# A change to a kernel

A Trainium2 kernel in raw Bass. Each change is traced through the code before it is run; then its result is given, and at the end why.

## The inputs

From the reference program:

~~~python
D_MODEL = 1024
BATCH = 1
SEQ = 256
DEPTH = 2
GRID_W = 64
CTX_LEN = 256
HEAD_DIM = 64
BLOCK = 128
WINDOW = 128
ROPE_BASE = 10000.0
NORM_EPS = 1e-6
NEG_INF = -1e30
N_BRANCH = 4
BRANCH_WIDTH = 256
RW_HEADS = 4
RW_WIDTH = RW_HEADS * HEAD_DIM
RW_DECAY_LORA = 64
RW_AAA_LORA = 64
RW_MV_LORA = 32
RW_GATE_LORA = 128
RW_GN_EPS = 64e-5
SW_HEADS = 4
SW_KV_HEADS = 2
MLA_HEADS = 4
MLA_NOPE = 64
MLA_ROPE = 32
MLA_V = 64
MLA_Q_RANK = 256
MLA_KV_RANK = 128
GA_HEADS = 4
GA_KV_HEADS = 2
D_FF = 3584
N_EXPERTS = 8
TOP_K = 2
D_FF_EXPERT = 3584
MOE_BLOCK = 128
IN_WIDTHS = (4 * RW_WIDTH,
             SW_HEADS * HEAD_DIM, SW_KV_HEADS * HEAD_DIM, SW_KV_HEADS * HEAD_DIM,
             MLA_Q_RANK, MLA_KV_RANK, MLA_ROPE,
             GA_HEADS * HEAD_DIM, GA_KV_HEADS * HEAD_DIM, GA_KV_HEADS * HEAD_DIM,
             N_BRANCH * D_MODEL)
kernel_name = 'hybrid_flow_backbone'
~~~

The reference program's inputs, by name, type and shape:

~~~text
x: float32 [1, 256, 1024]
c: float32 [1, 1024]
ctx: float32 [1, 256, 1024]
c_ctx: float32 [1024]
w_mod: float32 [2, 1024, 6144]
b_mod: float32 [2, 6144]
norm1: float32 [2, 1024]
norm2: float32 [2, 1024]
w_in: float32 [2, 1024, 6560]
w_branch: float32 [2, 4, 256, 1024]
w_out: float32 [2, 1024, 1024]
rw_mu: float32 [2, 2, 1024]
rw_w0: float32 [2, 2, 256]
rw_w1: float32 [2, 2, 256, 64]
rw_w2: float32 [2, 2, 64, 256]
rw_a0: float32 [2, 2, 256]
rw_a1: float32 [2, 2, 256, 64]
rw_a2: float32 [2, 2, 64, 256]
rw_v0: float32 [1, 256]
rw_v1: float32 [1, 256, 32]
rw_v2: float32 [1, 32, 256]
rw_g1: float32 [2, 256, 128]
rw_g2: float32 [2, 128, 256]
rw_k_k: float32 [2, 256]
rw_k_a: float32 [2, 256]
rw_r_k: float32 [2, 256]
rw_ln_w: float32 [2, 256]
rw_ln_b: float32 [2, 256]
sw_sink: float32 [2, 4]
mla_q_norm: float32 [2, 256]
mla_w_uq: float32 [2, 256, 384]
mla_kv_norm: float32 [2, 128]
mla_w_ukv: float32 [2, 128, 512]
ga_q_norm: float32 [2, 64]
ga_k_norm: float32 [2, 64]
ffn_w1: float32 [1, 1024, 3584]
ffn_w3: float32 [1, 1024, 3584]
ffn_w2: float32 [1, 3584, 1024]
moe_router: float32 [1, 1024, 8]
moe_w1: float32 [1, 8, 1024, 3584]
moe_w3: float32 [1, 8, 1024, 3584]
moe_w2: float32 [1, 8, 3584, 1024]
final_norm: float32 [1024]
~~~

## The kernel

This version passes the check below. Parts that the changes do not touch are left out, as marked.

~~~python
import numpy as np
import concourse.bass as bass
from concourse import mybir
from contextlib import ExitStack
P = 128
D = 1024
KD = D // P
CTX = 256
LAT = 256
TOK = CTX + LAT
DEPTH = 2
UW = 2048
UC = UW // KD
# ... lines 14 to 17 left out
NCH = TOK // CH
HD = 64
EXPERTS = 8
FF = 3584
FT = FF // P
# ... lines 23 to 27 left out
MOD_UNITS = 6 * D // UC
# ... lines 29 to 34 left out
for _name, _w in (("c", 8), ("cc", 8), ("b_mod", 96), ("norm1", 16), ("norm2", 16), ("final", 8), ("mu", 32),
                  ("w0", 8), ("a0", 8), ("v0", 2), ("k_k", 4), ("k_a", 4), ("r_k", 4), ("ln_w", 4), ("ln_b", 4),
                  ("mla_q", 4), ("mla_kv", 2), ("ga_q", 2), ("ga_k", 2), ("sink", 8), ("eps", 1), ("eps_kk", 1),
                  ("eps_gn", 1)):
# ... lines 39 to 43 left out
for _name, _w in (("w1", 256), ("a1", 256), ("g1", 256), ("v1", 64), ("w2", 256), ("a2", 256), ("g2", 256),
                  ("v2", 256), ("uq", 768), ("ukv", 512)):
    SM[_name] = _n
    _n += _w
# ... lines 48 to 71 stand in the diff
                    for at, mods, rest in zip(ATTENTION_IN, ATTENTION_MODS,
                                              (MERGE_UNITS + OUT_UNITS + FFN_IN_UNITS + FFN_OUT_UNITS,
                                               MERGE_UNITS + OUT_UNITS)))
assert LAYER_UNITS[1][-1] == DENSE_UNITS - 1
HALVES = [(u, b) for units in LAYER_UNITS for u in units for b in range(2)]
LAYER_END = (2 * len(LAYER_UNITS[0]), len(HALVES))
LAYER_START = (0, LAYER_END[0])
ATT_AT, GATE_AT = 8, 2 * PROJ_UNITS
OUT_AT = GATE_AT + 2 * MERGE_UNITS
FFN_AT = 2 * MIXER_UNITS
# ... lines 82 to 98 left out
ROWS = 43
MT, SG, MTMP = 20, 30, 38
NSQ, NR = 30, 38
# ... lines 102 to 105 left out
        rows, cols = key
        return self.ap[rows, cols.start - CTX:cols.stop - CTX]
class Book:
    def __init__(self, known):
        self.known, self.marks, self.count, self.known_next = known, {}, {}, {}
    def tick(self, sem, *step):
        self.count[sem.name] = self.count.get(sem.name, 0) + 1
        self.marks[step] = (sem.name, self.count[sem.name])
        return sem, 1
    def same(self, step, other):
        self.marks[other] = self.marks[step]
    def again(self, sem):
        self.count[sem.name] = 0
    def reached(self, sem):
        return self.count.get(sem.name, 0)
def backbone(nc, wstream, small, vecs, consts, router, xin, out, known):
    book = Book(known)
    ALU, ACT, AX = mybir.AluOpType, mybir.ActivationFunctionType, mybir.AxisListType
    ctx = ExitStack()
    with ctx:
# ... lines 126 to 133 left out
        xT = sb("xT", [P, KD, TOK])
        hT_at = nc.sbuf_base
        hT = sb("hT", [P, KD, TOK])
# ... lines 137 to 140 left out
        vec = sb("vec", [P, NVEC])
        cn = sb("cn", [P, NCN])
        csil = sb("csil", [P, KD, 32])
        modT = sb("modT", [P, DEPTH, 48, 2])
        gain = sb("gain", [P, DEPTH, 2, KD, 2])
        mu0 = sb("mu0", [P, KD])
        omka = sb("omka", [P, 2])
        half = sb("half", [P, 2, 2, NCH])
# ... lines 149 to 159 left out
        bank = [ctx.enter_context(nc.psum_tensor(f"bank{i}", [P, TOK], F32)) for i in range(8)]
# ... lines 161 to 163 left out
        x_loaded, vec_loaded, const_loaded = sem("x_loaded"), sem("vec_loaded"), sem("const_loaded")
        small_loaded, router_loaded, out_stored = sem("small_loaded"), sem("router_loaded"), sem("out_stored")
        products = sem("products")
# ... lines 167 to 169 left out
        tick = book.tick
        by_name = {s.name: s for s in (unit_used, products, vectors, scalars, pooled)}
        def done(*step):
            name, value = book.known.get(step, ("products", 1))
            return by_name[name], value
        def T(i, n=1):
            return arena[:, i, :] if n == 1 else arena[:, i:i + n, :]
        def V(name, i=0, n=1):
            return vec[:, VEC[name] + i:VEC[name] + i + n]
        def C(name, n=128, at=0):
            return cn[:, CN[name] + at:CN[name] + at + n]
        def S(name, at=0, n=128):
# ... lines 182 to 212 left out
        def q_blocks(l):
            lat = [(CTX, TOK), (CTX + P, TOK)]
            return lat if l == DEPTH - 1 else lat + [(0, CTX), (P, CTX)]
        def pairs_of(l):
            return [(br, q, nk, i, hs) for br in range(3) for q, nk in q_blocks(l) for i, hs in enumerate(((0, 3), (1, 2)))]
# ... lines 218 to 224 stand in the diff
        norm_jobs = [("mla_q", [CQ, CQ + 1], 256), ("mla_kv", [CKV], 128), ("ga_q", [GAQ], HD), ("ga_q", [GAQ + 1], HD),
                     ("ga_k", [GAK], HD)]
        norm_bank = (6, 7, 4, 5, 6)
        def lo(l):
            return 0 if l < DEPTH - 1 else CTX
# ... lines 230 to 259 left out
        h_low = part("h_low", [P, KD, TOK], hT_at)
        h_parts = {"rwkv": (split_tiles("h_high_rwkv", 16), split_tiles("h_low_rwkv", 24)),
                   "attention": (split_tiles("h_high_attention", 28), split_tiles("h_low_attention", 36)),
                   "gates": (split_tiles("h_high_gates", 8), h_low),
                   "ffn": (split_tiles("h_high_ffn", 30), h_low)}
# ... lines 265 to 267 left out
        hid_high, hid_low = split_tiles("hid_high", 38, 4), split_tiles("hid_low", 0, FT)
# ... lines 269 to 298 left out
        def _(sp):
# ... lines 300 to 311 left out
            for s in range(MOE_RING):
                if s < RING:
                    sp.wait_ge(unit_used, DENSE_UNITS - (DENSE_UNITS - 1 - s) % RING)
                else:
                    sp.wait_ge(*done("root", ("n2", 1)))
# ... lines 317 to 323 left out
            def load(first, j, q):
                s = q % MOE_RING
                sp.wait_ge(moe_used, j * MOE_UNITS + ((EXPERTS + 1) * MOE_UNITS + q - MOE_RING + 1))
                sp.dma_start(moe_slot(s)[0], wstream[first + q]).then_inc(moe_loaded[s], 16)
# ... lines 328 to 330 left out
            first = first_unit(0)
            for q in range(AHEAD):
                load(first, 0, q)
            with sp.If(again > 0):
                with sp.Fori(0, again) as j:
                    first = first_unit(j)
                    for q in range(AHEAD, MOE_UNITS):
                        load(first, j, q)
                    first = first_unit(j + 1)
                    for q in range(AHEAD):
                        load(first, j + 1, q)
            for k in (0, KD // 2):
                sp.wait_ge(*done("final", k + KD // 2 - 1))
                sp.dma_start(out[:, k:k + KD // 2, :], hT[:, k:k + KD // 2, CTX:TOK]).then_inc(out_stored, 16)
            sp.wait_ge(out_stored, 32)
        @block.tensor
        def _(pe):
            def mm(o, lhsT, rhs, first=True, last=True):
                return nc.tensor.matmul(o, lhsT, rhs, start=first, stop=last)
            def three(o, left, right, first, last):
                mm(o, left[0], right[0], first, False)
                mm(o, left[0], right[1], False, False)
                return mm(o, left[1], right[0], False, last)
            half = [0]
            def next_half():
                j = half[0]
                half[0] += 1
                u, cols = half_at(j)
                pe.wait_ge(*done("weights low", j))
                return j, wh[:, j % 4, :], ring_low[:, u % RING, cols]
            def half_done(ins, j, *step):
                u, _ = half_at(j)
                ins.then_inc(*tick(unit_used if j % 2 else products, *step))
                book.same(step, ("used", j))
            def project(o, w, stage, l, cols, width=P):
                high, low = h_parts[stage]
                for k in range(KD):
                    pe.wait_ge(*done("h low", stage, l, k))
# ... lines 369 to 371 left out
            def mod_row(l, m, b):
                u = MOD_AT[l, m]
                pe.wait_ge(unit_loaded[u % RING], 16 * (u // RING + 1))
                w = ring[:, u % RING, :]
                for k in range(KD):
                    g = k % 4
# ... lines 378 to 402 stand in the diff
                    ins = mm(bank[b][:, cols], C("ones"), T(NSQ + k)[:, cols], k == 0, k == KD - 1)
                if KD - 1 in some:
                    ins.then_inc(*tick(products, "mean square", tag))
            def rwkv_in(l):
                for t in range(8):
                    j, *w = next_half()
                    if t >= 4:
                        pe.wait_ge(*done("f0", l, t - 4))
# ... lines 411 to 416 stand in the diff
                    for k in range(2):
                        ins = mm(bank[n][0:wid, :], S(name, k * wid, wid), T(Z_ + k), k == 0, k == 1)
# ... lines 419 to 427 left out
                for j in range(2):
                    pe.wait_ge(*done("kk square", l, j))
                    mm(bank[j][:], C("heads"), T(TMP_ + j)).then_inc(*tick(products, "kk sum", l, j))
# ... lines 431 to 457 left out
            def carry_u0(l, m):
# ... lines 459 to 461 left out
                else:
                    pe.wait_ge(*done("group end", l, m - 1))
# ... lines 464 to 601 left out
            def attention_in(l):
# ... lines 603 to 663 left out
                both = []
                def values(b):
# ... lines 666 to 669 left out
                    high, low = h_parts["attention"]
# ... lines 671 to 720 left out
            def attention(l):
                pairs, mods = pairs_of(l), ATTENTION_MODS[l]
# ... lines 723 to 772 left out
                for n in range(steps_of(l)):
                    if n < len(pairs):
                        scores(n)
                    if n < len(mods):
                        if n:
                            pe.wait_ge(*done("mod", *mods[n - 1]))
                        mod_row(*mods[n], 7)
                    if 3 <= n < len(pairs) + 3:
                        head(n - 3)
# ... lines 782 to 788 stand in the diff
                for cp in range(4):
                    for i in range(8):
                        j, *w = next_half()
# ... lines 792 to 794 left out
                        elif n == 0:
                            pe.wait_ge(*done("head out", l, last, 1))
                        half_done(project(bank[n % 4][:, cols], w, "gates", l, cols), j, "gate product", l, n)
                    both = [next_half() for _ in range(2)]
                    for i in range(8):
# ... lines 800 to 803 left out
                        for k in range(2):
                            y = i // 2 * 2 + k
                            at = slice(y * P, (y + 1) * P)
                            pe.wait_ge(*done("y low", l, y))
# ... lines 808 to 813 left out
                for t in range(KD):
# ... lines 815 to 819 left out
                    for k in range(KD):
                        at = slice(k * P, (k + 1) * P)
                        pe.wait_ge(*done("m low", l, k))
# ... lines 823 to 828 left out
            def dense_ffn(l):
                for p in range(PAIRS):
                    for part_ in range(2):
                        for c in range(2):
                            t = 2 * p + c
                            j, *w = next_half()
                            if t >= 4:
# ... lines 836 to 853 stand in the diff
            for l in range(DEPTH):
                if l:
                    mean_square(("n1", l), slice(0, TOK))
# ... lines 857 to 883 left out
            mm(bank[6][:, 16:24], C("ones"), picked[:, 1, :], False, True).then_inc(*tick(products, "ranks"))
# ... lines 885 to 894 left out
            def expert_pass(i):
                def three(o, left, cols, q, first, last):
                    high, low = moe_high(q), moe_slot(q)[1]
                    mm(o, left[0], high[:, cols], first, False)
                    mm(o, left[0], low[:, cols], False, False)
                    return mm(o, left[1], high[:, cols], False, last)
                book.again(moe_used)
                def turn_hidden(p):
                    pe.wait_ge(*in_pass(i, "hidden", p))
                    pe.wait_ge(*(in_pass(i, "hidden low", p - 2) if p >= 2 else in_pass(i - 1, "hidden low", PAIRS - 2 + p)))
# ... lines 905 to 907 left out
                    ins.then_inc(*tick(e_products, "hidden turned", p))
                def scatter_last(g):
                    if g < 2:
                        pe.wait_ge(*in_pass(i - 1, "y kept", g))
                        pe.wait_ge(*in_pass(i - 1, "gathered low", g))
# ... lines 913 to 915 left out
                for p in range(PAIRS):
                    for b in range(2):
                        q = 2 * p + b
                        pe.wait_ge(*(in_pass(i, "low", q) if q >= AHEAD else in_pass(i - 1, "next low", q)))
                        if q == 0:
                            pe.wait_ge(*in_pass(i - 1, "gathered low", 1))
                        if b == 0:
                            pe.wait_ge(*(in_pass(i, "hidden", p - 2) if p >= 2 else in_pass(i - 1, "hidden", PAIRS - 2 + p)))
# ... lines 924 to 939 left out
                            ins = nc.tensor.transpose(bank[0][:, t * P:(t + 1) * P], pm[:, 1, t, :], C("ident"))
# ... lines 941 to 945 left out
                for q in range(PAIRS):
                    if q == 0:
                        pe.wait_ge(*in_pass(i - 1, "y kept", 0))
                        pe.wait_ge(*in_pass(i - 1, "y kept", 1))
                        pe.wait_ge(*in_pass(i, "hidden low", PAIRS - 2))
                    if q == PAIRS - 1:
                        pe.wait_ge(*in_pass(i, "hidden low", PAIRS - 1))
                    pe.wait_ge(*in_pass(i, "low", 2 * PAIRS + q))
# ... lines 954 to 965 left out
            pe.wait_ge(*done("first picked"))
            for b in range(2):
                gather_tokens(b).then_inc(*tick(products, "first gathered", b))
# ... lines 969 to 976 left out
            pe.wait_ge(*done("last kept", 0))
            pe.wait_ge(*done("last kept", 1))
            for g in range(4):
                if g >= 2:
                    pe.wait_ge(*done("last added", g - 2))
                scatter_rows(g).then_inc(*tick(products, "last scattered", g))
                if g >= 1:
                    mean_square(("final",), slice(CTX, TOK), 2, range(2 * g - 2, 2 * g))
# ... lines 985 to 991 stand in the diff
                act.wait_ge(scalars, book.reached(scalars))
            def root(o, i, scale, eps, *step):
                f(o, i, ACT.Sqrt, scale=scale, bias=eps).then_inc(*tick(scalars, *step))
            def square(tag, k, cols):
                f(T(NSQ + k)[:, cols], xT[:, k, cols], ACT.Square).then_inc(*tick(scalars, "square", tag, k))
# ... lines 997 to 1023 stand in the diff
                    j = split[0]
                    split[0] += 1
                    u, cols = half_at(j)
                    act.wait_ge(unit_loaded[u % RING], 16 * (u // RING + 1))
                    if j >= 4:
                        act.wait_ge(*done("used", j - 4))
# ... lines 1030 to 1068 stand in the diff
                    act.wait_ge(*done("f product", l, t))
                    f(T(t), bank[t % 4][:], ACT.Copy).then_inc(*tick(scalars, "f", l, t))
                    f(T(R_ + t), bank[t % 4][:], ACT.Copy, scale=mu0[:, t:t + 1]).then_inc(*tick(scalars, "f0", l, t))
                    weights_high(min(at + t + 5, at + ATT_AT))
                for n, (name, func, dst) in enumerate((("w1", ACT.Tanh, TH_), ("a1", ACT.Copy, AH_),
                                                       ("g1", ACT.Sigmoid, GH_), ("v1", ACT.Copy, VH_))[:3 + l]):
# ... lines 1075 to 1077 left out
                for j in range(2):
                    act.wait_ge(*done("g product", l, j))
                    if j == 0:
                        act.wait_ge(*done("shift", l, 7))
                    f(T(G_ + j), bank[4 + j][:], ACT.Copy).then_inc(*tick(scalars, "g", l, j))
                if l:
                    for j in range(2):
                        act.wait_ge(*done("v product", l, j))
                        f(T(Q_ + j), bank[6 + j][:], ACT.Sigmoid, bias=V("v0", j)).then_inc(*tick(scalars, "v gate", l, j))
# ... lines 1087 to 1097 left out
                def exps(d, j):
# ... lines 1099 to 1106 left out
                    if j:
                        f(edec[:, d], half[:, d], ACT.Exp).then_inc(*tick(scalars, "chunk decay", l, d))
                for j in range(2):
                    exps(0, j)
                for i in range(2):
                    act.wait_ge(*done("v turned", l, i))
                    f(T(VT_ + i), bank[6 + i][:], ACT.Copy).then_inc(*tick(scalars, "v tokens", l, i))
# ... lines 1114 to 1118 left out
                def solve(n):
                    def copy(o, i, *step):
                        f(o, i, ACT.Copy).then_inc(*tick(scalars, *step, l, n, p))
# ... lines 1122 to 1206 left out
                for h in range(4):
                    act.wait_ge(*done("q up", l, h))
                    f(T(QC + h)[0:96, cols], bank[4 + h][0:96, cols], ACT.Copy).then_inc(*tick(scalars, "q taken", l, h))
                taken(7)
                for h in range(4):
                    act.wait_ge(*done("k up", l, h))
                    f(T(KC + h)[0:HD, :], bank[4 + h][0:HD, :], ACT.Copy).then_inc(*tick(scalars, "k taken", l, h))
# ... lines 1214 to 1218 left out
                for h in range(4):
                    act.wait_ge(*done("roped", l, 4))
                    f(T(KC + h)[HD:96, :], T(KPE)[HD:96, :], ACT.Copy).then_inc(*tick(scalars, "kpe spread", l, h))
# ... lines 1222 to 1227 left out
                for i in range(2):
                    act.wait_ge(*done("v up", l, i))
                    f(T(VC + i), bank[6 + i][:], ACT.Copy).then_inc(*tick(scalars, "v taken", l, i))
                pairs, mods = pairs_of(l), ATTENTION_MODS[l]
# ... lines 1232 to 1245 left out
                def turned(n):
                    nk = pairs[n][2]
                    for s in range(2):
# ... lines 1249 to 1251 left out
                        f(T(PTB + s)[:, 0:nk], bank[4 + s][:, 0:nk], ACT.Copy).then_inc(*tick(scalars, "turned", l, n, s))
                for n in range(steps_of(l)):
# ... lines 1254 to 1260 stand in the diff
                        mod_bias(*mods[n], 7)
                    if n < len(pairs):
                        probs(n)
                    if GATE_AT < weights_due(l, n):
                        weights_high(at + min(weights_due(l, n), GATE_AT + 4))
# ... lines 1266 to 1268 left out
                def y_part(y):
                    act.wait_ge(*(done("branch a", l, y) if y < 2 else done("head out", l, len(pairs) - 1, 1)))
                    f(y_high[y // 4][:, y % 4, cols], T(y)[:, cols], ACT.Copy).then_inc(*tick(scalars, "y high", l, y))
                def m_part(k):
                    act.wait_ge(*done("merged", l, k // 2 * 8 + 6 + k % 2))
                    f(m_high[:, k, cols], T(MT + k)[:, cols], ACT.Copy).then_inc(*tick(scalars, "m high", l, k))
                for n in range(32):
# ... lines 1276 to 1281 left out
                    weights_high(at + GATE_AT + n // 8 * 10 + n % 8 + 5)
                for k in range(KD):
                    m_part(k)
# ... lines 1285 to 1293 stand in the diff
                    for t in range(FT):
                        act.wait_ge(*done("w1", l, t))
                        if t >= 2:
                            act.wait_ge(*done("hidden", l, t - 2))
                        f(T(28 + t % 2), bank[t % 4][:], ACT.Silu).then_inc(*tick(scalars, "silu", l, t))
                        weights_high(at + FFN_AT + t // 2 * 4 + (5 if t % 2 == 0 else 8))
                    for k in range(FT):
                        weights_high(at + DOWN_AT + k + 1)
                        act.wait_ge(*done("hidden", l, k))
                        if k >= 4:
                            act.wait_ge(*done("used", at + DOWN_AT + k - 4))
                        f(hid_high[:, k % 4, :], T(k), ACT.Copy).then_inc(*tick(scalars, "hidden high", l, k))
            for q in range(AHEAD):
                act.wait_ge(moe_loaded[q], 16)
                f(moe_high(q), moe_slot(q)[0], ACT.Copy).then_inc(*tick(scalars, "first high", q))
# ... lines 1309 to 1314 left out
            def expert_pass(i):
                def keep(o, src, after, *name):
                    act.wait_ge(*in_pass(i, *after))
                    f(o, src, ACT.Copy).then_inc(*tick(e_scalars, *name))
                def high(q):
                    act.wait_ge(moe_loaded[q % MOE_RING], i * (16 * MOE_UNITS // MOE_RING) + 16 * (q // MOE_RING + 1))
                    act.wait_ge(*in_pass(i, "spent", q - AHEAD))
                    f(moe_high(q), moe_slot(q)[0], ACT.Copy).then_inc(*tick(e_scalars, "high", q))
                def next_high(q):
                    act.wait_ge(moe_loaded[q], (i + 1) * (16 * MOE_UNITS // MOE_RING) + 16)
                    act.wait_ge(*in_pass(i, "spent", MOE_UNITS - AHEAD + q))
                    f(moe_high(q), moe_slot(q)[0], ACT.Copy).then_inc(*tick(e_scalars, "next high", q))
# ... lines 1327 to 1330 left out
                for p in range(PAIRS):
                    high(2 * p + AHEAD)
                    act.wait_ge(*in_pass(i, "spent", 2 * p + 1))
                    act.wait_ge(*(in_pass(i, "hidden", p - 2) if p >= 2 else in_pass(i - 1, "hidden", PAIRS - 2 + p)))
                    f(gact[:, p % 2, :], bank[3 + p % 2][:, 0:UC], ACT.Silu).then_inc(*tick(e_scalars, "silu", p))
# ... lines 1336 to 1351 left out
                act.wait_ge(*in_pass(i, "next high", AHEAD - 1))
                f(es[:, 3:4], V("eps"), ACT.Copy)
                book.known_next[("pass", e_scalars.name)] = book.reached(e_scalars)
            for b in range(2):
                act.wait_ge(*done("first gathered", b))
                f(xh[:, 4 * b:4 * b + 4, :], bank[b][:].rearrange("p (k t) -> p k t", k=4), ACT.Copy)\
                    .then_inc(*tick(scalars, "first kept", b))
# ... lines 1359 to 1368 left out
            f(dn[:, 3:4], V("eps"), ACT.Copy).then_inc(*tick(scalars, "last kept", 0))
            squares(("final",), slice(CTX, TOK), (1, 2), 2)
        @block.vector
        def _(dve):
            vx = nc.vector
            def own():
                dve.wait_ge(vectors, book.reached(vectors))
            def step(ins, *name):
                ins.then_inc(*tick(vectors, *name))
            fresh = [0]
            def chain(ins):
# ... lines 1380 to 1399 stand in the diff
                    j = split[0]
                    split[0] += 1
                    u, cols = half_at(j)
# ... lines 1403 to 1421 stand in the diff
                    raw = T(t).rearrange("p (s n) -> p s n", s=2)
                    o = T(R_ + t).rearrange("p (s n) -> p s n", s=2)
                    chain(vx.scalar_tensor_tensor(o[:, :, 1:], raw[:, :, :-1], V("mu", 16 * l + t), o[:, :, 1:],
                                                  ALU.mult, ALU.add))
                    step(vx.scalar_tensor_tensor(o[:, :, :-1], raw[:, :, 1:], V("mu", 16 * l + 8 + t), o[:, :, :-1],
                                                 ALU.mult, ALU.add), "shift", l, t)
                    weights_low(min(at + t + 5, at + ATT_AT))
# ... lines 1429 to 1460 left out
                    ins = vx.tensor_tensor_scan(s[:, cc], C("ones"), w[:, cc], 0.0, ALU.mult, ALU.add)
# ... lines 1462 to 1523 left out
            def solve(l, n):
                d, c = groups[n]
                up, low = ("0", "1") if d == 0 else ("1", "0")
# ... lines 1527 to 1541 left out
                    step(vx.tensor_tensor(FG[:, p, 0], DD[:, p, 1], mask("ident"), ALU.add), "F1", l, n, p)
# ... lines 1543 to 1549 left out
                def add(kind, b, at, name):
# ... lines 1551 to 1573 left out
                    step(vx.tensor_tensor(FG[:, p, 1], DD[:, p, 0], mask("ident"), ALU.add), "G1", l, n, p)
# ... lines 1575 to 1646 left out
            def attention(l):
                pairs = pairs_of(l)
                scale = [HD ** -0.5, 96 ** -0.5, HD ** -0.5]
                def both(n):
# ... lines 1651 to 1695 left out
            def merge(l):
# ... lines 1697 to 1699 left out
                for y in range(KD):
                    weights_low(at + GATE_AT + min(y + 4, 8))
                    dve.wait_ge(*done("y high", l, y))
                    step(vx.tensor_tensor(y_low[:, y, cols], T(y)[:, cols], y_high[y // 4][:, y % 4, cols].bitcast(F32),
                                          ALU.subtract), "y low", l, y)
                def m_low_part(k):
                    dve.wait_ge(*done("m high", l, k))
# ... lines 1707 to 1726 left out
                m_low_part(7)
                weights_low(at + OUT_AT + 4)
                for t in range(KD):
# ... lines 1730 to 1742 stand in the diff
                head_norm(l)
                attention_prep(l)
# ... lines 1745 to 1755 stand in the diff
                            weights_low(at + FFN_AT + 2 * t + 6)
                        dve.wait_ge(*done("silu", l, t))
                        dve.wait_ge(*done("w3", l, t))
                        step(vx.tensor_tensor(T(t), T(28 + t % 2), bank[4 + t % 4][:], ALU.mult), "hidden", l, t)
                        weights_low(at + FFN_AT + (2 * t + 7 if t % 2 == 0 else 2 * t + 6))
                    for k in range(FT):
                        weights_low(at + DOWN_AT + k + 1)
                        dve.wait_ge(*done("hidden high", l, k))
                        step(vx.tensor_tensor(hid_low[:, k, :], T(k), hid_high[:, k % 4, :].bitcast(F32), ALU.subtract),
                             "hidden low", l, k)
# ... lines 1766 to 1771 stand in the diff
            chain(ins)
            for n, pick in enumerate((pick1, pick2)):
                chain(vx.reduce_max(top[:, n, :], logit[:], AX.X))
                chain(vx.tensor_tensor(pick[:], logit[:], top[:, n, :].unsqueeze(2).to_broadcast([P, 2, 8]), ALU.is_equal))
                for t in range(2):
                    ins = vx.tensor_tensor_scan(scan8[:, t, :], C("ones", 8), pick[:, t, :], 0.0, ALU.mult, ALU.add)
# ... lines 1778 to 1786 left out
            def rest(q):
                raw, low = moe_slot(q)
# ... lines 1789 to 1791 left out
                    ins = vx.tensor_scalar(pm[:, 0, t, :], C("iota", SLOTS), pass_rank[:, t, bass.ds(e, 1)], None,
                                           ALU.is_equal)
                return ins
            dve.wait_ge(*done("first high", 0))
# ... lines 1796 to 1801 left out
            for q in range(1, AHEAD):
                dve.wait_ge(*done("first high", q))
                rest(q)
            for b in range(2):
                dve.wait_ge(*done("first kept", b))
# ... lines 1807 to 1819 left out
            chain(vx.tensor_tensor_scan(over[:, 1, :], C("ones", 8), over[:, 0, :], 0.0, ALU.mult, ALU.add))
# ... lines 1821 to 1830 left out
                chain(vx.tensor_tensor(over[:, 2, :], over[:, 2, :], C("lane8", 8), ALU.mult))
# ... lines 1832 to 1836 left out
            def expert_pass(i):
                dve.wait_ge(*in_pass(i - 1, "gates turned"))
                for t in range(2):
                    ins = vx.tensor_scalar(pm[:, 1, t, :], C("iota", SLOTS), pass_rank[:, t, bass.ds(i, 1)],
                                           pass_gate[:, t, bass.ds(i, 1)], ALU.is_equal, ALU.mult)
                ins.then_inc(*tick(e_vectors, "gates picked"))
                def low(q):
# ... lines 1844 to 1896 left out
            for g in range(4):
                dve.wait_ge(*done("last scattered", g))
# ... lines 1899 to 1909 left out
def layouts(x, ctx, c, c_ctx, w_mod, b_mod, norm1, norm2, w_in, w_branch, w_out, rw_mu, rw_w0, rw_w1, rw_w2,
# ... lines 1911 to 1949 left out
    def by_rows(m):
        nonlocal n
        for a in range(0, m.shape[0], 2 * P):
            stream[n].reshape(P, 2, D)[:] = m[a:a + 2 * P].reshape(2, P, D).transpose(1, 0, 2)
# ... lines 1954 to 1960 stand in the diff
        modulation(*lm)
    merge(0)
    for a in range(0, FF, UC):
        put(ffn_w1[0].reshape(KD, P, FF)[:, :, a:a + UC])
        put(ffn_w3[0].reshape(KD, P, FF)[:, :, a:a + UC])
# ... lines 1966 to 2011 left out
def constants():
    cn = np.zeros((P, NCN), np.float32)
    def put(name, m):
        cn[:m.shape[0], CN[name]:CN[name] + m.shape[1]] = m
    row, col = np.arange(P)[:, None], np.arange(P)[None, :]
# ... lines 2017 to 2053 left out
    put("iota", np.tile(np.arange(256.0), (P, 1)))
    put("lane8", np.tile(np.arange(8.0), (P, 1)))
# ... lines 2056 to 2072 left out
~~~

## The check

Each version is built for the chip and then run in the instruction-level simulator with its race detector on. The run must end, and the outputs must be finite and agree with the reference within bounds. A version can fail by a data race, a semaphore race, a deadlock, NaN or inf, wrong values, a read of memory that it has not written, or a refusal by the build. The simulator fills memory that was never written with NaN and refuses most reads of bytes that still belong to an earlier tile.

## Change 1, to the kernel above

~~~diff
--- before.py
+++ after.py
@@ -48,24 +48,26 @@
 NSM = _n
 CN = {}
 _n = 0
-for _name, _w in (("ident", 128), ("ones", 128), ("heads", 128), ("rot64", 128), ("rot96", 128), ("tri", 128),
+for _name, _w in (("ones", 128), ("sel", 2), ("ident", 128), ("heads", 128), ("rot64", 128), ("rot96", 128), ("tri", 128),
                   ("cos64", 256), ("sin64", 256), ("cos96", 256), ("sin96", 256), ("band", 512),
                   ("strict0", 128), ("strict1", 128), ("incl0", 128), ("incl1", 128),
-                  ("near0", 128), ("near1", 128), ("far0", 128), ("far1", 128), ("iota", 256), ("lane8", 8), ("sel", 2)):
+                  ("near0", 128), ("near1", 128), ("far0", 128), ("far1", 128), ("iota", 256), ("lane8", 8)):
     CN[_name] = _n
     _n += _w
 NCN = _n
+FIRST_CN = CN["ident"]
 PROJ_UNITS, MERGE_UNITS, OUT_UNITS = 10, 20, 4
 MIXER_UNITS = PROJ_UNITS + MERGE_UNITS + OUT_UNITS
 FFN_IN_UNITS, FFN_OUT_UNITS = 2 * PAIRS, FT // 2
 DENSE_UNITS = 2 * MOD_UNITS + 2 * MIXER_UNITS + FFN_IN_UNITS + FFN_OUT_UNITS
 EARLY_MODS = 2 * D // UC
+EARLY_ORDER = [m for pair in range(EARLY_MODS // 2) for m in (pair, EARLY_MODS // 2 + pair)]
 ATTENTION_MODS = ([(0, m) for m in range(EARLY_MODS, MOD_UNITS)] + [(1, m) for m in range(EARLY_MODS)],
                   [(1, m) for m in range(EARLY_MODS, MOD_UNITS)])
 ATTENTION_IN = [EARLY_MODS + PROJ_UNITS]
 ATTENTION_IN.append(ATTENTION_IN[0] + len(ATTENTION_MODS[0]) + MERGE_UNITS + OUT_UNITS + FFN_IN_UNITS + FFN_OUT_UNITS
                     + PROJ_UNITS)
-MOD_AT = {(0, m): m for m in range(EARLY_MODS)}
+MOD_AT = {(0, m): n for n, m in enumerate(EARLY_ORDER)}
 for _at, _mods in zip(ATTENTION_IN, ATTENTION_MODS):
     MOD_AT.update({lm: _at + n for n, lm in enumerate(_mods)})
 LAYER_UNITS = tuple([at - PROJ_UNITS + u for u in range(PROJ_UNITS)] + [at + len(mods) + u for u in range(rest)]
@@ -218,7 +220,7 @@
         def steps_of(l):
             return max(len(pairs_of(l)) + 3, len(ATTENTION_MODS[l]))
         def weights_due(l, n):
-            return GATE_AT + 2 * (n - len(ATTENTION_MODS[l]) + 3)
+            return GATE_AT + 2 * (n - steps_of(l) + 3)
         rope_jobs = [("qc", 0), ("qc", 1), ("qc", 2), ("qc", 3), ("kpe", 0), ("gaq", 0), ("gaq", 1), ("gak", 0),
                      ("swk", 0), ("swq", 0), ("swq", 1)]
         rope_tile = {"swq": SWQ, "swk": SWK, "gaq": GAQ, "gak": GAK, "qc": QC, "kpe": KPE}
@@ -378,25 +380,25 @@
                     ins = mm(bank[b][32 * g:32 * g + 32, 0:UC], csil[:, k, :], w[:, k * UC:(k + 1) * UC],
                              k < 4, k >= 4)
                 ins.then_inc(*tick(unit_used, "mod row product", l, m))
-            def mod_turn(l, m, b):
+            def mod_turn(l, m, half, b):
                 pe.wait_ge(*done("mod row", l, m))
                 for c in range(2):
-                    at = (m % 2 * 2 + c) * P
+                    at = (half * 2 + c) * P
                     ins = mm(bank[b][:, UC + 2 * c:UC + 2 * c + 2], T(ROWS)[:, at:at + P], C("sel", 2))
                 ins.then_inc(*tick(products, "mod product", l, m))
             def first_modulation():
                 pe.wait_ge(*done("csil rest"))
-                for m in range(EARLY_MODS + 1):
-                    if m < EARLY_MODS:
-                        if m >= 2:
-                            pe.wait_ge(*done("mod row", 0, m - 2))
-                        mod_row(0, m, m % 2)
-                    if m >= 1:
-                        if m >= 3:
-                            pe.wait_ge(*done("mod", 0, m - 3))
-                        mod_turn(0, m - 1, 3 - m % 2)
-                    if 2 <= m < 6:
-                        mean_square(("n1", 0), slice(0, TOK), 4, range(2 * m - 4, 2 * m - 2))
+                for n in range(EARLY_MODS + 1):
+                    if n < EARLY_MODS:
+                        if n >= 2:
+                            pe.wait_ge(*done("mod row", 0, EARLY_ORDER[n - 2]))
+                        mod_row(0, EARLY_ORDER[n], n % 2)
+                    if n >= 1:
+                        if n >= 3:
+                            pe.wait_ge(*done("mod", 0, EARLY_ORDER[n - 3]))
+                        mod_turn(0, EARLY_ORDER[n - 1], (n - 1) % 2, 3 - n % 2)
+                    if n == 0:
+                        mean_square(("n1", 0), slice(0, TOK), 4)
             def mean_square(tag, cols, b=0, some=range(KD)):
                 for k in some:
                     pe.wait_ge(*done("square", tag, k))
@@ -411,6 +413,7 @@
                     half_done(project(bank[t % 4][:], w, "rwkv", l, slice(0, TOK)), j, "f product", l, t)
             def low_rank(l):
                 pe.wait_ge(small_loaded, 16 * (l + 1))
+                pe.wait_ge(const_loaded, 32)
                 pe.wait_ge(*done("shift", l, 7))
                 for n, name in enumerate(("w1", "a1", "g1") + (("v1",) if l else ())):
                     wid = 32 if name == "v1" else P
@@ -782,7 +785,7 @@
                     if 2 <= n < len(pairs) + 2:
                         turn(n - 2)
                     if n < len(mods):
-                        mod_turn(*mods[n], 7)
+                        mod_turn(*mods[n], n % 2, 7)
             def merge(l):
                 cols = slice(lo(l), TOK)
                 last = len(pairs_of(l)) - 1
@@ -836,18 +839,31 @@
                                 pe.wait_ge(*done("silu" if part_ == 0 else "hidden", l, t - 4))
                             ins = project(bank[4 * part_ + t % 4][:], w, "ffn", l, slice(0, TOK))
                             half_done(ins, j, "w1" if part_ == 0 else "w3", l, t)
-                for k in range(FT):
+                def down(k, t, w):
+                    at = slice(t * P, (t + 1) * P)
+                    return three(bank[t][:], (w[0][:, at], w[1][:, at]), (hid_high[:, k % 4, :], hid_low[:, k, :]),
+                                 k == 0, k == FT - 1)
+                last = range(FT - 3, FT)
+                for k in range(FT - 3):
                     j, *w = next_half()
                     pe.wait_ge(*done("hidden low", l, k))
                     for t in range(KD):
-                        at = slice(t * P, (t + 1) * P)
                         if k == 0:
                             pe.wait_ge(*(done("silu", l, FT - 4 + t) if t < 4 else done("hidden", l, FT - 8 + t)))
-                        ins = three(bank[t][:], (w[0][:, at], w[1][:, at]), (hid_high[:, k % 4, :], hid_low[:, k, :]),
-                                    k == 0, k == FT - 1)
-                        if k == FT - 1 and t < KD - 1:
-                            ins.then_inc(*tick(products, "down product", l, t))
-                    half_done(ins, j, "down product" if k == FT - 1 else "down half", l, KD - 1 if k == FT - 1 else k)
+                        ins = down(k, t, w)
+                    half_done(ins, j, "down half", l, k)
+                held = {}
+                for t in range(KD):
+                    for k in last:
+                        if t == 0:
+                            held[k] = next_half()
+                            pe.wait_ge(*done("hidden low", l, k))
+                        j, *w = held[k]
+                        ins = down(k, t, w)
+                        if t == KD - 1:
+                            half_done(ins, j, *(("down product", l, t) if k == FT - 1 else ("down half", l, k)))
+                    if t < KD - 1:
+                        ins.then_inc(*tick(products, "down product", l, t))
             pe.wait_ge(*done("silu c"))
             pe.wait_ge(const_loaded, 16)
             first_modulation()
@@ -985,7 +1001,7 @@
             mean_square(("final",), slice(CTX, TOK), 2, range(6, 8))
         @block.scalar
         def _(act):
-            act.dma_start(cn[:], consts).then_inc(const_loaded, 16)
+            act.dma_start(cn[:, 0:FIRST_CN], consts[:, 0:FIRST_CN]).then_inc(const_loaded, 16)
             def f(o, i, func, **kw):
                 return nc.scalar.activation(o, i, func, **kw)
             def own():
@@ -997,27 +1013,31 @@
             def rms_root(tag, cols, b):
                 act.wait_ge(*done("mean square", tag))
                 root(T(NR)[:, cols], bank[b][:, cols], 1.0 / D, V("eps"), "root", tag)
-            def squares(tag, cols, after, b=0):
+            def squares(tag, cols, after, b=0, first_weights=None, begin=KD):
                 for k in range(KD):
                     act.wait_ge(*done("residual", *after, k))
                     square(tag, k, cols)
+                    if k >= begin:
+                        weights_high(first_weights + k - begin + 1)
                 rms_root(tag, cols, b)
             def h_high(stage, l, k, cols):
                 high, _ = h_parts[stage]
                 f(high[:, k, cols], hT[:, k, cols], ACT.Copy).then_inc(*tick(scalars, "h high", stage, l, k))
-            def modulate(l, which, cols_of, stage=None):
-                for k in range(KD):
+            def modulate(l, which, cols_of, stage=None, some=range(KD)):
+                for k in some:
                     act.wait_ge(*done("x scaled", (f"n{which}", l), k))
+                    act.wait_ge(*done("gains", l, which - 1, k // 2))
+                    act.wait_ge(*done("mod", l, EARLY_MODS // 2 + k // 2 if which == 1 else MOD_UNITS - 1))
                     for n, (cols, s) in enumerate(cols_of):
                         ins = f(hT[:, k, cols], hT[:, k, cols], ACT.Identity, scale=gain[:, l, which - 1, k, s:s + 1],
                                 bias=modT[:, l, (which - 1) * 24 + k, s:s + 1])
                     ins.then_inc(*tick(scalars, "h", l, which, k))
-                    if stage and k:
+                    if stage and k > some[0]:
                         act.wait_ge(*done("h", l, which, k - 1))
                         h_high(stage, l, k - 1, slice(0, TOK))
                 if stage:
-                    act.wait_ge(*done("h", l, which, KD - 1))
-                    h_high(stage, l, KD - 1, slice(0, TOK))
+                    act.wait_ge(*done("h", l, which, some[-1]))
+                    h_high(stage, l, some[-1], slice(0, TOK))
             split = [0]
             def weights_high(upto):
                 while split[0] < upto:
@@ -1030,39 +1050,39 @@
                     f(wh[:, j % 4, :], ring[:, u % RING, cols], ACT.Copy).then_inc(*tick(scalars, "weights high", j))
             act.wait_ge(vec_loaded, 16)
             f(csil[:, :, 0:2], V("c", 0, 16).rearrange("p (s k) -> p k s", s=2), ACT.Silu).then_inc(*tick(scalars, "silu c"))
-            act.wait_ge(x_loaded, 16)
-            def mod_row(l, m, b):
+            def mod_row(l, m, half, b):
                 act.wait_ge(*done("mod row product", l, m))
-                f(T(ROWS)[:, m % 2 * UC:(m % 2 + 1) * UC], bank[b][:, 0:UC], ACT.Copy).then_inc(*tick(scalars, "mod row", l, m))
+                f(T(ROWS)[:, half * UC:(half + 1) * UC], bank[b][:, 0:UC], ACT.Copy).then_inc(*tick(scalars, "mod row", l, m))
             def mod_bias(l, m, b):
                 act.wait_ge(*done("mod product", l, m))
                 for c in range(2):
                     ins = f(modT[:, l, 2 * m + c, :], bank[b][:, UC + 2 * c:UC + 2 * c + 2], ACT.Identity,
                             bias=V("b_mod", 48 * l + 2 * m + c))
                 ins.then_inc(*tick(scalars, "mod", l, m))
-            for m in range(EARLY_MODS + 1):
-                if m < EARLY_MODS:
-                    if m >= 2:
-                        act.wait_ge(*done("mod product", 0, m - 2))
-                    mod_row(0, m, m % 2)
-                if m >= 1:
-                    mod_bias(0, m - 1, 3 - m % 2)
-                if m < 4:
-                    for k in (2 * m, 2 * m + 1):
+            both = [(slice(0, CTX), 1), (slice(CTX, TOK), 0)]
+            for n in range(EARLY_MODS + 1):
+                if n < EARLY_MODS:
+                    if n >= 2:
+                        act.wait_ge(*done("mod product", 0, EARLY_ORDER[n - 2]))
+                    mod_row(0, EARLY_ORDER[n], n % 2, n % 2)
+                if n >= 1:
+                    mod_bias(0, EARLY_ORDER[n - 1], 3 - n % 2)
+                if n == 0:
+                    act.wait_ge(x_loaded, 16)
+                    for k in range(KD):
                         square(("n1", 0), k, slice(0, TOK))
-                if m == 5:
+                if n == 2:
                     rms_root(("n1", 0), slice(0, TOK), 4)
+                if n >= 4 and n % 2 == 0:
+                    modulate(0, 1, both, "rwkv", range(0 if n == 4 else n - 2, n))
+            act.dma_start(cn[:, FIRST_CN:NCN], consts[:, FIRST_CN:NCN]).then_inc(const_loaded, 16)
             act.dma_start(sm[:], small[0]).then_inc(small_loaded, 16)
             act.dma_start(router_w[:], router).then_inc(router_loaded, 16)
             for l in range(DEPTH):
-                both = [(slice(0, CTX), 1), (slice(CTX, TOK), 0)]
+                at, end = LAYER_START[l], LAYER_END[l]
                 if l == 1:
-                    squares(("n1", l), slice(0, TOK), (0, 2))
-                act.wait_ge(*done("gains", l, 0))
-                act.wait_ge(*done("mod", l, EARLY_MODS - 1))
-                at, end = LAYER_START[l], LAYER_END[l]
-                weights_high(at + 1)
-                modulate(l, 1, both, "rwkv")
+                    squares(("n1", l), slice(0, TOK), (0, 2), 0, at, KD - 1)
+                    modulate(l, 1, both, "rwkv")
                 weights_high(at + 4)
                 act.wait_ge(*done("shift weights", l))
                 for t in range(8):
@@ -1254,7 +1274,7 @@
                     if n < len(mods):
                         if n >= 2:
                             act.wait_ge(*done("mod product", *mods[n - 2]))
-                        mod_row(*mods[n], 7)
+                        mod_row(*mods[n], n % 2, 7)
                     if 2 <= n < len(pairs) + 2:
                         turned(n - 2)
                     if n < len(mods):
@@ -1285,9 +1305,7 @@
                 weights_high(at + OUT_AT + KD)
                 if l == 0:
                     act.dma_start(sm[:], small[1]).then_inc(small_loaded, 16)
-                squares(("n2", l), cols, (l, 1), 4)
-                act.wait_ge(*done("gains", l, 1))
-                act.wait_ge(*done("mod", l, MOD_UNITS - 1))
+                squares(("n2", l), cols, (l, 1), 4, at + FFN_AT, KD if l else KD // 2)
                 modulate(l, 2, both if l == 0 else both[1:], "ffn" if l == 0 else None)
                 if l == 0:
                     weights_high(at + FFN_AT + 4)
@@ -1380,20 +1398,35 @@
                 fresh[0] += 1
                 ins.then_inc(*tick(vectors, "chain", fresh[0]))
                 own()
-            def gains(l, which):
-                dve.wait_ge(*done("mod", l, MOD_UNITS - 1 if which else EARLY_MODS - 1))
-                sc = modT[:, l, 24 * which + 8:24 * which + 16, :]
-                g = V(("norm1", "norm2")[which], KD * l, KD).unsqueeze(2).to_broadcast([P, KD, 2])
-                step(vx.scalar_tensor_tensor(gain[:, l, which], sc, 1.0, g, ALU.add, ALU.mult), "gains", l, which)
-            def scale_x(tag, cols):
+            def gains(l, which, pair=None):
+                first, count = (0, KD) if pair is None else (2 * pair, 2)
+                dve.wait_ge(*done("mod", l, (MOD_UNITS - 1 if which else EARLY_MODS - 1) if pair is None else
+                                  EARLY_MODS // 2 + pair))
+                sc = modT[:, l, 24 * which + 8 + first:24 * which + 8 + first + count, :]
+                g = V(("norm1", "norm2")[which], KD * l + first, count).unsqueeze(2).to_broadcast([P, count, 2])
+                step(vx.scalar_tensor_tensor(gain[:, l, which, first:first + count], sc, 1.0, g, ALU.add, ALU.mult),
+                     "gains", l, which, first // 2)
+                if pair is None:
+                    for other in range(1, KD // 2):
+                        book.same(("gains", l, which, 0), ("gains", l, which, other))
+            def scale_x(tag, cols, l=None, stage=None):
                 if tag == ("n2", 1):
                     vx.memset(ys[:], 0.0)
                     vx.memset(ptg, 0.0)
                     chain(vx.memset(acc[:], 0.0))
                 dve.wait_ge(*done("root", tag))
                 chain(vx.reciprocal(T(NR)[:, cols], T(NR)[:, cols]))
-                for k in range(KD):
-                    step(vx.tensor_tensor(hT[:, k, cols], xT[:, k, cols], T(NR)[:, cols], ALU.mult), "x scaled", tag, k)
+                early = tag == ("n1", 0)
+                if early:
+                    gains(0, 0, 0)
+                    gains(0, 0, 1)
+                for k in range(KD + 4 if stage else KD):
+                    if k >= 4 and stage:
+                        if early and k in (8, 10):
+                            gains(0, 0, k // 2 - 2)
+                        h_low(stage, l, k - 4, slice(0, TOK))
+                    if k < KD:
+                        step(vx.tensor_tensor(hT[:, k, cols], xT[:, k, cols], T(NR)[:, cols], ALU.mult), "x scaled", tag, k)
             split = [0]
             def weights_low(upto):
                 while split[0] < upto:
@@ -1403,19 +1436,20 @@
                     dve.wait_ge(*done("weights high", j))
                     step(vx.tensor_tensor(ring_low[:, u % RING, cols], ring[:, u % RING, cols],
                                           wh[:, j % 4, :].bitcast(F32), ALU.subtract), "weights low", j)
+            def h_low(stage, l, k, cols):
+                high, low = h_parts[stage]
+                dve.wait_ge(*done("h high", stage, l, k))
+                step(vx.tensor_tensor(low[:, k, cols], hT[:, k, cols], high[:, k, cols].bitcast(F32), ALU.subtract),
+                     "h low", stage, l, k)
             def h_lows(stage, l, cols):
-                high, low = h_parts[stage]
                 for k in range(KD):
-                    dve.wait_ge(*done("h high", stage, l, k))
-                    step(vx.tensor_tensor(low[:, k, cols], hT[:, k, cols], high[:, k, cols].bitcast(F32), ALU.subtract),
-                         "h low", stage, l, k)
-            def shift(l):
+                    h_low(stage, l, k, cols)
+            def shift_weights(l):
                 chain(vx.tensor_tensor(mu0[:], V("mu", 16 * l, 8), V("mu", 16 * l + 8, 8), ALU.add))
                 chain(vx.tensor_scalar(mu0[:], mu0[:], -1.0, 1.0, ALU.mult, ALU.add))
                 step(vx.tensor_scalar(omka[:], V("k_a", 2 * l, 2), -1.0, 1.0, ALU.mult, ALU.add), "shift weights", l)
+            def shift(l):
                 at = LAYER_START[l]
-                weights_low(at + 1)
-                h_lows("rwkv", l, slice(0, TOK))
                 weights_low(at + 4)
                 for t in range(8):
                     dve.wait_ge(*done("f0", l, t))
@@ -1730,13 +1764,14 @@
                     dve.wait_ge(*done("out product", l, t))
                     residual(l, 1, t, bank[t % 4])
                     weights_low(min(at + OUT_AT + t + 5, at + OUT_AT + KD))
+                    if l == 0 and t >= KD // 2:
+                        weights_low(at + FFN_AT + t - KD // 2 + 1)
             step(vx.memset(csil[:, :, 2:32], 0.0), "csil rest")
             for l in range(DEPTH):
                 if l:
                     gains(l, 0)
-                scale_x(("n1", l), slice(0, TOK))
-                if l == 0:
-                    gains(l, 0)
+                shift_weights(l)
+                scale_x(("n1", l), slice(0, TOK), l, "rwkv")
                 shift(l)
                 features(l)
                 scans(l)
@@ -1745,11 +1780,9 @@
                 attention(l)
                 gains(l, 1)
                 merge(l)
-                scale_x(("n2", l), slice(lo(l), TOK))
+                scale_x(("n2", l), slice(lo(l), TOK), l, None if l else "ffn")
                 if l == 0:
                     at = LAYER_START[l]
-                    weights_low(at + FFN_AT + 1)
-                    h_lows("ffn", l, slice(0, TOK))
                     weights_low(at + FFN_AT + 4)
                     for t in range(FT):
                         if t % 2 == 0:
@@ -1766,6 +1799,7 @@
                     for t in range(KD):
                         dve.wait_ge(*done("down product", l, t))
                         residual(l, 2, t, bank[t])
+                    weights_low(LAYER_START[1] + 1)
             dve.wait_ge(*done("logits"))
             for t in range(2):
                 ins = vx.tensor_copy(logit[:, t, :], bank[1 + 6 * t][:, 0:8])
@@ -1954,7 +1988,7 @@
             n += 1
     def modulation(l, m):
         side_by_side(w_mod[l].reshape(KD, P, 6 * D)[:, :, m * UC:(m + 1) * UC])
-    for m in range(EARLY_MODS):
+    for m in EARLY_ORDER:
         modulation(0, m)
     projections(0)
     for lm in ATTENTION_MODS[0]:
~~~

### Trace

1. The hunks in order:
 - Constants: `ones` and `sel` move to columns 0..129 of `cn`; `FIRST_CN` = 130; `EARLY_ORDER` and `MOD_AT` change.
 - `weights_due` counts from `steps_of(l)`.
 - PE `mod_turn` takes `half`; `first_modulation` follows `EARLY_ORDER`, banks 0..4.
 - `low_rank` gains `const_loaded` >= 32; attention passes `n % 2`.
 - `dense_ffn` holds the last three down halves, banks 0..7.
 - ACT splits the `cn` DMA, changes `squares` and `modulate`, and runs layer 0's modulation inside the early loop. `x_loaded` moves to n == 0.
 - ACT attention and the n2 site follow suit.
 - DVE: `gains` by pair, `scale_x` with `h_low`, and `shift_weights` split off from `shift`.
 - DVE weight splits move, and the call order changes.
 - Host: the stream writes early modulation units in `EARLY_ORDER`.

2. Stream order. `EARLY_MODS` = 2*1024/256 = 8, so `EARLY_ORDER` = [0,4,1,5,2,6,3,7]. `MOD_AT[0,4]` = 1, and the host puts modulation 4 second. The two sides agree.

3. Early banks. At n the row product uses bank n%2 and waits for "mod row" of order[n-2]. The turn uses bank 3-n%2: bank 2 at n=1, bank 3 at n=2, bank 2 at n=3 after `done("mod", 0, EARLY_ORDER[0])`. At n=8 the turn takes order[7] = 7, half 1, bank 3. ACT writes half n%2 after "mod product" of order[n-2]. Attention lists start at even m (8, then (1,0) at n=16), so `n % 2` selects the same halves as before.

4. Could the mean square deadlock at n=0? PE does row 0, then waits for square 7. ACT takes row 0, waits for x, and squares 0..7 before needing row product 4. PE then continues. `rms_root` at n=2 follows the mean square. No cycle forms.

5. Early modulation. At n=4 ACT has biased 0,4,1,5 and handles k=0..3, needing `gains` pairs 0 and 1. DVE issues those right after the reciprocal. DVE then scales 0..3, and at k=4 waits for "h high" 0, which ACT reaches with "x scaled" 1. At k=8 DVE waits for mod 6, biased at n=6; at k=10 for mod 7, biased at n=8. ACT's `range(4,6)` and `range(6,8)` match. The shift half needs mod k//2, which precedes mod 4+k//2 in the order. Low tiles 24..31 overlap `NSQ` tiles 30 and 31, but DVE has waited for "root", which follows PE's last read of the squares. This closes.

6. For a whole-layer call, `book.same` maps gains marks 0 to 1..3, so `done("gains", l, which - 1, k // 2)` finds its tick. In n2, `h_low` subtracts in place in `hT` after "h high" of that k, and the high tiles 30..37 are written after the mean square consumed them.

7. The constants split. PE waits for 16 before using `ones` and `sel`. ACT issues the second `cn` DMA only after mod products that follow that wait, so its increments cannot fill the first 16. The 32 wait in `low_rank` covers the later `ident` and `heads` on PE. The Trainium skill page on DMA says only the full increment means all data has landed, and both waits are full. Some DVE uses of `cn` lie on left-out lines.

8. Held down halves. FT=28, so k = 25,26,27 use `hid_high` slots 1,2,3 and three distinct `wh` slots. Conversion of k=27 needs "used" 23, already signalled, so loading all three before releasing any is satisfiable. For t=0..6 the k=27 matmul ticks "down product"; at t=7 the halves release in order 25,26,27. Each bank still has one start at k=0 and one stop at k=27.

9. Weight splits. In layer 0 n2, ACT at k=4 converts half FFN_AT, whose slot needs out half OUT_AT+4 used; residual 4 implies that. DVE waits for it after residual 4. At k=7 the same holds for OUT_AT+7. For layer 1, half `at` needs down half 24, ordered through residual 7. DVE asks for it after all its residuals. `weights_due` for layer 0 has 27 steps: n=24 gives GATE_AT, n=26 gives GATE_AT+4, later than before but complete.

10. `shift_weights`. Formerly these instructions stood in `shift(l)`, called after `scale_x`. That came after `dve.wait_ge(*done("root", tag))`, and ACT reaches a root only after `act.wait_ge(vec_loaded, 16)`. That chain ordered DVE's reads of `vec`. The new DVE sequence for l=0 is:
 `step(vx.memset(csil[:, :, 2:32], 0.0), "csil rest")`, then `shift_weights(0)`, then `scale_x`.
 Question: who orders the load of `vec` before `chain(vx.tensor_tensor(mu0[:], V("mu", 16 * l, 8), V("mu", 16 * l + 8, 8), ALU.add))`? `if l: gains(l, 0)` is skipped. The memset has no wait. `step` only increments `vectors`. `chain` does its `own()` wait after the instruction, and on `vectors` alone. The start of the DVE block defines helpers without a wait on `vec_loaded`, and the lines printed immediately before the memset belong to `merge`. The same holds for the read of `V("k_a", 0, 2)` into `omka`.

11. Following it with values: `vectors` is 1 after the memset, then the add reads 16 `mu` columns with `vec_loaded` possibly 0. The DMA writing `vec` shares no wait with this DVE instruction. The Trainium skill's DMA page puts roughly 2 µs of fixed cost on a DMA, while DVE has one small memset ahead of the read. The read probably comes before the data, giving NaN in `mu0`; either way the access pair is unordered. ACT's later wait for "shift weights" orders the use of `mu0`, not its inputs. For l=1 the read is safe, since the layer 0 chain has passed `vec_loaded`.

12. Weighing. The modulation pipeline, down product and constants split close on the printed lines. The unordered read of `vec` by DVE against its load is present on every schedule. NaN or a never-written read is its other face, depending on timing. Only a wait on a left-out line at block level would save it. The forecast is a data race on `vec` at the first `shift_weights`.

Verdict before the run: it fails with a data race (chance of passing: 12 in 100).

### Result

The version read memory that it had not written, or went out of bounds.

~~~text
RuntimeError: Attempt to read data for sbuf tensor vec (id: 13) accessed memory that's uninitialized
~~~

## Trying a fix

Steps 10 and 11 found this fault: the message's uninitialized tensor `vec` is what `shift_weights(0)` reads without `vec_loaded`. The repair must supply 16 on DVE before that call; a wait after the `csil` memset leaves "csil rest" undelayed and keeps the new call order.

~~~diff
--- before.py
+++ after.py
@@ -1768,4 +1768,5 @@
                         weights_low(at + FFN_AT + t - KD // 2 + 1)
             step(vx.memset(csil[:, :, 2:32], 0.0), "csil rest")
+            dve.wait_ge(vec_loaded, 16)
             for l in range(DEPTH):
                 if l:
~~~

The wait orders the whole `vec` load before both `mu` reads and the `k_a` read. ACT already waits for the same 16 before its first activation, so no cycle should form, and no counted tick changes. What remains is a fault hidden behind the early stop: likeliest a reader of the later `cn` columns on a left-out line, or an overlap of tiles in the early modulation. The printed orders close, so a pass is likelier than not. Chance of passing: 80 in 100.

The patched version passed the check.

The pass confirms that the missing order of the `vec` load before `shift_weights(0)` was the fault; the patched version was not run on a chip. The patch cures it: one wait, ahead of the `mu` and `k_a` reads. The change's early position of `shift_weights`, before "root", is kept. The forecast's worry about later `cn` columns was a guess at left-out lines. No hunk was tested alone.

## Why change 1 failed

The check states the rule: no read of memory that the version has not written. Before the change, these reads followed `scale_x` in `shift(l)`; its wait for "root" protected them, since ACT passes `act.wait_ge(vec_loaded, 16)` before producing a root. A chip would be exposed too: the Trainium skill's DMA page says that only the full 16 means the data has landed, so `mu0` and `omka` could be built from stale bytes.

The trace in hindsight. Steps 10 and 11 found the true call and the missing wait. Step 12 missed in naming the symptom: "The forecast is a data race on `vec`". The run stopped at the read itself: no race was reported, and the NaN in `mu0` that step 11 thought probable was not what the check showed. Step 11 had already noted that the read has one small memset ahead of it. The one small memset ahead of the read made bytes not yet written the likelier first finding; step 12 kept it only as the "other face, depending on timing".

The hedge in step 12 about a block-level wait on a left-out line was fair, because parts of the DVE block are not printed. The failing run and the pass of the patched version settled it: no such wait protected the read. No second fault showed.

To carry over. When a change moves instructions ahead of a wait in an engine's program, list every loaded tensor they read and find that engine's wait, direct or through another engine, ahead of the new position. If the read comes almost at once after the start, expect an uninitialized read rather than a race report.
